# A change to a kernel

A Trainium2 kernel in raw Bass. Each change is traced through the code before it is run; then its result is given, and at the end why.

## The inputs

From the reference program:

~~~python
D_MODEL = 2048
BATCH = 1
SEQ = 256
DEPTH = 2
D_MIX = D_MODEL
HEAD_DIM = 128
N_HEADS_A = 8
N_HEADS_B = 8
D_A = N_HEADS_A * HEAD_DIM
D_B = N_HEADS_B * HEAD_DIM
IDX_HEADS = 16
IDX_DIM = 64
TOPK_MAX = 256
Q_BLOCK = 128
RET_CHUNK = 128
N_BUCKETS = 32
MAX_EXACT = 16
MAX_DISTANCE = 128
ROPE_BASE = 10000.0
EPS = 1e-6
IN_SIZES = (D_A, HEAD_DIM, HEAD_DIM, D_A, IDX_HEADS * IDX_DIM, IDX_DIM, IDX_HEADS, D_B, D_B, D_B, D_B)
N_IN = 2 * D_A + 2 * HEAD_DIM + IDX_HEADS * IDX_DIM + IDX_DIM + IDX_HEADS + 4 * D_B
DEPTH_2 = 1
PLE_DIM = 256
D_CONV = D_MODEL // 2
CONV_K = 3
D_REC = D_MODEL // 2
HG_HEAD_DIM = 128
HG_HEADS = D_REC // HG_HEAD_DIM
HG_VDIM = D_REC // HG_HEADS
CHUNK = 64
LB_FLOOR = 1e-30
IN_SPLITS = [D_CONV, D_CONV, D_CONV, D_CONV,
             D_REC, D_REC, D_REC, D_REC,
             D_MODEL, D_MODEL]
IN_COLS = sum(IN_SPLITS)
_drawn_inputs = setup_inputs
def setup_inputs(seed=0):
    out = dict(first_inputs(seed))
    for name, value in second_inputs(seed + 1).items():
        if name != "x":
            out[name + "_2"] = value
    return out
def setup_inputs(seed=0):
    import zlib
    import numpy as np
    out = dict(_drawn_inputs(seed))
    spreads = {}
    factors = {'q_norm_gain': 8.0,
     'k_norm_gain': 8.0,
     'ret_norm_gain': 4.968,
     'norm_mix_g_2': 4.236,
     'hg_norm_g_2': 64.0,
     'ple_norm_g_2': 64.0,
     'final_norm_g_2': 7.743,
     'p_2': 8.0,
     'w_ple_gate_2': 8.0,
     'w_ple_proj_2': 8.0}
    for name, (base, spread) in spreads.items():
        noise = np.random.default_rng([zlib.crc32(name.encode()), seed]).standard_normal(out[name].shape)
        drawn = base * np.exp(spread * noise) if base else spread * noise
        out[name] = __import__('jax').numpy.asarray(drawn.astype(out[name].dtype))
    for name, factor in factors.items():
        out[name] = (out[name] * factor).astype(out[name].dtype)
    return out
~~~

## The kernel

This version passes the check below. Parts that the changes do not touch are left out, as marked.

~~~python
from contextlib import ExitStack, contextmanager
import math
import numpy as np
import concourse.bass as bass
# ... lines 5 to 10 stand in the diff
ACT = mybir.ActivationFunctionType
AX = mybir.AxisListType.X
ds = bass.ds
P = 128
D = 2048
S = 256
M = S // P
KT = D // P
DEPTH = 2
HD = 128
NH = 8
# ... lines 22 to 24 left out
NB = 32
EXACT, MAXD = 16, 128
EPS = 1e-6
SCALE = HD ** -0.5
CH = 512
QA = 0
KA = QA + DA
VA = KA + HD
GA = VA + HD
# ... lines 34 to 40 left out
N_IN = GB + DA
NCH = N_IN // CH
TAIL = N_IN - NCH * CH
IN2 = 6 * D
C_ID = 0
# ... lines 46 to 59 left out
    _at += _k
# ... lines 61 to 66 stand in the diff
    k = np.zeros((P, C_N), np.float32)
# ... lines 68 to 90 left out
    def __init__(self, eng, sem, start=0):
        self.eng, self.sem, self.n, self.i, self.per, self.base = eng, sem, start, None, 0, 0
# ... lines 93 to 95 left out
    def skip(self, n):
        self.n += n
    def ahead(self, n):
        v = self.next(n)
        self.n -= n
        return v
@contextmanager
def loop(eng, turns, per):
    with eng.Fori(0, turns) as i:
        for s, n in per.items():
            s.i, s.per, s.base, s.n = i, n, s.n, 0
        yield i
        for s, n in per.items():
            assert s.n == n, (s.sem, s.n, n)
            s.i, s.n, s.base = None, s.base + turns * n, 0
def bc(ap, n):
    return ap.unsqueeze(len(ap.shape)).broadcast_to([*ap.shape, n])
def build(nc, x, c, positions, rel_bias, norm_gain, w_mod, b_mod, w_in, q_norm_gain, k_norm_gain, ret_norm_gain,
# ... lines 114 to 116 left out
    with ctx:
        def sb(name, shape, dt=F32):
            return ctx.enter_context(nc.sbuf_tensor(name, shape, dt))
        def sem(name):
            return ctx.enter_context(nc.semaphore(name))
        xres = sb("xres", [P, M, D])
        ht_hi = sb("ht_hi", [P, KT, S], F32R)
        ht_lo = sb("ht_lo", [P, KT, S], F32R)
        proj = sb("proj", [P, M, 8192])
        raw = sb("raw", [P, RAW, 4, CH])
# ... lines 127 to 132 left out
        modc = sb("modc", [P, DEPTH * 48])
        acol = sb("acol", [P, DEPTH * KT])
# ... lines 135 to 139 left out
        st = sb("st", [P, 64])
# ... lines 141 to 143 left out
        ident = kst[:, C_ID:C_ID + P]
        maskt = kst[:, C_MASK:C_MASK + 2 * P]
        eps = kst[:, C_EPS:C_EPS + 1]
# ... lines 147 to 156 stand in the diff
        pcol_i = proj[:, 1, 7168:7170].bitcast(I32)
        pcol = proj[:, 1, 7170:7172]
# ... lines 159 to 164 stand in the diff
            return vcol[:, V1[n][0] + i:V1[n][0] + i + k]
        def v2(n, i=0, k=1):
            return vcol[:, P + V2[n][0] + i:P + V2[n][0] + i + k]
        bias = scr[:, 0:3072].rearrange("p (h k) -> p h k", h=NH)
# ... lines 169 to 173 left out
        ttmp2 = scr[:, 5632:6144].rearrange("p (b t) -> p b t", b=2)
# ... lines 175 to 193 left out
        def level_views(dst, src):
            for n in range(LEVELS):
                h = 64 >> n
                dv, sv = (a.rearrange("p (n two t) -> p n two t", two=2, t=h) for a in (dst[:, n, :], src))
# ... lines 198 to 204 stand in the diff
        tps = ctx.enter_context(nc.psum_tensor("tps", [P, 2, CH], F32))
        sps = ctx.enter_context(nc.psum_tensor("sps", [P, 2, CH], F32))
# ... lines 207 to 210 left out
        s_x = sem("s_x")
# ... lines 212 to 219 left out
        raw_read = sem("raw_read")
# ... lines 221 to 228 left out
        mod_taken = sem("mod_taken")
# ... lines 230 to 234 left out
        s_levels = sem("s_levels")
# ... lines 236 to 241 stand in the diff
        onehot_used = sem("onehot_used")
# ... lines 243 to 248 left out
        rstd_ready = sem("rstd_ready")
        turn_in = sem("turn_in")
        turned = sem("turned")
        turn_hi = sem("turn_hi")
        turn_lo = sem("turn_lo")
# ... lines 254 to 327 left out
        wm = [ktiles(w_mod[l]) for l in range(DEPTH)]
        wi = [ktiles(w_in[l]) for l in range(DEPTH)]
        wo = [ktiles(w_out[l]) for l in range(DEPTH)]
# ... lines 331 to 333 left out
        def full(w):
            return lambda j, col, n: w[:, 4 * j:4 * j + 4, ds(col, n)]
        def two(j, col, n):
# ... lines 337 to 342 stand in the diff
            free = Seen(sp, raw_read)
            sp.dma_start(kst[:, :], consts).then_inc(s_const, 16)
            sp.dma_start(vcol[0:96, 0:P], b_mod.rearrange("l (k p) -> (l k) p", p=P)).then_inc(s_vec, 16)
            sp.dma_start(vcol[96:128, 0:P], norm_gain.rearrange("l (k p) -> (l k) p", p=P)).then_inc(s_vec, 16)
# ... lines 347 to 355 left out
            def pieces(src, col, n, width=CH, kts=4):
                for j in range(RAW):
                    sp.wait_ge(raw_read, free.next(2))
                    sp.dma_start(raw[:, j, 0:kts, 0:width], src(j, col, width)).then_inc(raw_landed[j], 16)
            def with_mod(src, col, mod, mod_col):
                for j in range(4):
                    for n, (w, at) in enumerate(((src, col), (mod, mod_col))):
                        slot = (2 * j + n) % RAW
                        sp.wait_ge(raw_read, free.next(2))
# ... lines 365 to 390 stand in the diff
            with loop(sp, 4, {free: 8}) as i:
                pieces(two, i * CH, CH)
# ... lines 393 to 404 left out
        def _(pe):
# ... lines 406 to 411 left out
# ... lines 412 to 419 stand in the diff
                        pe.wait_ge(turn_lo, t_lo.next())
# ... lines 421 to 429 stand in the diff
                            if x < 7 and 2 * x + 2 >= turning:
                                turn_pair(x + 1)
                            if x == 7:
                                pe.wait_ge(turn_lo, t_lo.ahead(2))
# ... lines 434 to 436 left out
                        for u, kt in enumerate(kts):
                            for m in range(M):
                                hi_m, lo_m = (a[:, kt, m * P:(m + 1) * P] for a in (ht_hi, ht_lo))
                                start, stop = x % group == 0 and u == 0, x % group == group - 1 and u == len(kts) - 1
                                o = acc[:, buf, m, 0:width]
                                pe.matmul(o, hi_m, w_hi[:, slot, u, 0:width], start=start, stop=False)
# ... lines 443 to 469 stand in the diff
                with loop(pe, n, {t_in: 2, t_lo: 2}):
                    for b in range(2):
                        pe.wait_ge(turn_in, t_in.next())
                        pe.wait_ge(turn_lo, t_lo.next())
                        for m in range(M):
                            tr = pe.transpose(tps[:, b, m * P:(m + 1) * P], xn[:, b, m, :], ident)
                        tr.then_inc(turned, 1)
            pe.wait_ge(s_vec, 16 * 11)
            pe.wait_ge(s_const, 16)
# ... lines 479 to 496 stand in the diff
                                   start=True, stop=True)
                mm.then_inc(keys_spread, 1)
            def look_up(n):
                if n == 16:
                    pe.wait_ge(bias_ready, 1)
                pe.wait_ge(onehot_ready, n + 1)
                w, g0 = (S, 2 * n) if n < 16 else (P, 4 * (n - 16))
                for e in range(CH // w):
                    c = KPG * NH * (g0 + e)
                    for m in range(w // P):
                        o = bias_cols[m][:, c:c + KPG * NH]
                        mm = pe.matmul(o, onehot[:, n % 2, e * w + m * P:e * w + (m + 1) * P], rb_diag,
                                       start=True, stop=True)
                mm.then_inc(onehot_used, 1)
            pe.wait_ge(buckets_ready, 1)
            pe.wait_ge(pick_ready, 1)
# ... lines 513 to 526 stand in the diff
# ... lines 527 to 560 left out
            def gate_and_keys(l, x):
                if x == 4:
                    pe.wait_ge(mod_taken, 1 + 12 * (l + 1))
                    pe.transpose(tps[0:KT, 0, 0:P], modc[:, l * 48 + 32:l * 48 + 48], ident).then_inc(gate_turned, 1)
                if x == 10:
                    pe.wait_ge(gate_rows, gt.next())
                    pe.wait_ge(k_ready, kr.next())
                    for m in range(M):
                        tr = pe.transpose(tps[:, 0, S + m * P:S + (m + 1) * P], xn[:, 1, m, :], ident)
                    tr.then_inc(k_turned, 1)
            def heads(t, x, first):
# ... lines 572 to 577 stand in the diff
                        for m in range(M):
                            tr = pe.transpose(tps[:, b, m * P:(m + 1) * P], xn[:, b, m, :], ident)
                        tr.then_inc(qn_turned, 1)
# ... lines 581 to 591 left out
                    if x % 8 == 7:
# ... lines 593 to 596 left out
                        pe.matmul(sps[:, b, P:S], pt[:, b, S:S + P], v[1], start=False,
# ... lines 598 to 603 stand in the diff
                        pe.wait_ge(rot_done, rd.next())
                        for w, col in enumerate((QB, KB)):
# ... lines 606 to 617 left out
                    if n == 4:
# ... lines 619 to 623 left out
                        pe.matmul(sps[:, b, P:S], rst[:, b, S:S + P], v[1], start=False,
# ... lines 625 to 638 stand in the diff
# ... lines 639 to 706 left out
        def _(act):
# ... lines 708 to 721 left out
            def link(ins):
# ... lines 723 to 738 stand in the diff
                        if x % halves == 0:
                            act.wait_ge(raw_landed[j], landed[j].next(16))
# ... lines 741 to 755 left out
                        if side:
                            side(t, x, first)
# ... lines 758 to 771 stand in the diff
                               **kw).then_inc(turn_hi, 1)
            xr = Seen(act, x_ready, 2)
            rsum = Seen(act, row_summed)
            def row_squares(g, at):
                for m in range(M):
                    act.activation(proj[:, m, at + g * CH:at + (g + 1) * CH], xres[:, m, g * CH:(g + 1) * CH], ACT.Square,
                                   accum_out=st[:, 56 + 4 * m + g:57 + 4 * m + g]).then_inc(squares_ready, 1)
            def row_root():
                act.wait_ge(row_summed, rsum.next())
                act.activation(st[:, 2:4], st[:, 0:2], ACT.Sqrt, bias=eps, scale=1.0 / D).then_inc(root_ready, 1)
            act.wait_ge(vec_turned, 1)
            link(act.activation(vcol[:, :], tps[:, 0, 0:P + NV2], ACT.Copy))
            act.activation(v2("c", 0, KT), v2("c", 0, KT), ACT.Silu).then_inc(vec_ready, 1)
# ... lines 785 to 791 stand in the diff
                    act.wait_ge(onehot_used, n - 1)
                act.activation(o, key_cols[:, n % 2, :], ACT.Abs, bias=kst[:, C_NB:C_NB + 1]).then_inc(spread_read, 1)
                act.wait_ge(spread_read, n + 1)
                act.activation(o, o, ACT.Relu, bias=ones, scale=-1.0).then_inc(onehot_ready, 1)
                if n == 16 or n == 17:
                    act.wait_ge(onehot_used, 16)
                    act.activation(bias[:, :, (n - 16) * P:(n - 15) * P],
                                   bias_cols[n - 16].rearrange("p (k h) -> p h k", h=NH), ACT.Copy).then_inc(bias_ready, 1)
# ... lines 800 to 809 stand in the diff
            gtu, grd, gout = Seen(act, gate_turned), Seen(act, gate_rows), Seen(act, gate_out)
            def to_proj(width=CH, func=ACT.Copy, base=0, step=CH):
                def evac(g, b):
# ... lines 813 to 815 left out
            for l in range(DEPTH):
# ... lines 817 to 882 left out
                def retention(u):
# ... lines 884 to 896 left out
                    if u % 6 == 3 and u >= 9:
                        act.wait_ge(ret_var, rvar.next())
                        act.activation(st[:, 0:4], mv[:, :, 1], ACT.Sqrt, bias=eps).then_inc(ret_root, 1)
                down6, down4, down2 = (to_proj(base=a * CH, step=-CH) for a in (6, 4, 2))
# ... lines 901 to 911 stand in the diff
                      prior=(up12, 1))
                def last_pair_and_gates(t, x, first):
# ... lines 914 to 917 left out
                    if first and x == 1:
                        retention(27)
                    if first and x == 4:
# ... lines 921 to 927 stand in the diff
            row_root()
# ... lines 929 to 1008 left out
        def _(dve):
# ... lines 1010 to 1020 left out
            def link(ins):
                ins.then_inc(dve_link, 1)
                dve.wait_ge(dve_link, linked.next())
# ... lines 1024 to 1039 stand in the diff
                                          raw[:, j, 2 * (x % halves):2 * (x % halves) + 2, 0:width],
                                          w_hi[:, x % SPL, :, 0:width].bitcast(F32), ALU.subtract).then_inc(raw_read, 1)
                        own.skip(1)
                        if turning is not None and first and turning <= 2 * x < 16:
                            for k in (2 * x, 2 * x + 1):
# ... lines 1045 to 1056 stand in the diff
                        if side:
                            side(t, x, first)
                body(0, True)
                if turns > 1:
# ... lines 1061 to 1086 stand in the diff
                else:
# ... lines 1088 to 1099 left out
            r = dve.tensor_scalar(bucket, rel, 0.0, float(EXACT), ALU.max, ALU.min)
# ... lines 1101 to 1107 stand in the diff
            dve.wait_ge(vec_ready, 1)
            lp = v2("lb_param_2", 0, NH)
            dve.tensor_tensor(lb_t[:, 0, :], lp, lp, ALU.subtract).then_inc(lb_stats, 1)
# ... lines 1111 to 1118 stand in the diff
                for u in range(2):
                    if q or u:
                        dve.wait_ge(raw_read, own.ahead(0))
# ... lines 1122 to 1131 stand in the diff
                dve.wait_ge(mod_summed, m_sum.next())
                dve.tensor_tensor(modc[:, ds(cm * 4, 4)], tps[:, 1, 0:4], vcol[:, ds(V1["b_mod"][0] + cm * 4, 4)],
# ... lines 1134 to 1145 stand in the diff
                link(r)
# ... lines 1147 to 1158 left out
            def lower_bound():
# ... lines 1160 to 1165 left out
                link(dve.tensor_scalar(lbc[:, NH:2 * NH], lb_t[:, 1, :], 1e-30, None, ALU.max))
# ... lines 1167 to 1180 stand in the diff
            gar, xfree, mbr = Seen(dve, ga_ready), Seen(dve, x_ready), Seen(dve, idx_causal)
            mbd = Seen(dve, mb_ready)
            mtk = Seen(dve, mod_taken, 1)
            for l in range(DEPTH):
# ... lines 1185 to 1246 left out
                def outputs(col):
                    for b in range(2):
                        dve.wait_ge(probs_ready, prb.next())
                        link(dve.reciprocal(st[:, 52 + 2 * b:54 + 2 * b], st[:, 48 + 2 * b:50 + 2 * b]))
                        dve.wait_ge(heads_out, ho.next())
                        for m in range(M):
                            g = proj[:, m, ds(col + b * HD, HD)]
                            r = dve.scalar_tensor_tensor(g, sps[:, b, m * P:(m + 1) * P], st[:, 52 + 2 * b + m:53 + 2 * b + m],
                                                         g, ALU.mult, ALU.mult)
                        r.then_inc(y_ready, 1)
# ... lines 1257 to 1269 left out
                def retention(u):
# ... lines 1271 to 1288 left out
                    if u % 6 == 4 and u >= 10:
                        dve.wait_ge(ret_root, rrt.next())
                        link(dve.reciprocal(st[:, 4:8], st[:, 0:4]))
                        for n in range(4):
                            col = VB + (2 * (u // 6 - 1) + n // 2) * HD
# ... lines 1294 to 1313 stand in the diff
                gar.skip(1)
                def gated(g, b):
# ... lines 1316 to 1322 left out
                def last_pair(t, x, first):
                    if first and x == 0:
# ... lines 1325 to 1331 stand in the diff
            bsc = hb.rearrange("p (m t) -> p m t", m=M)
# ... lines 1333 to 1426 left out
            def embedding(g, b):
                e = proj[:, :, g * CH:(g + 1) * CH]
                ins = dve.tensor_tensor(e, acc[:, b, :, :], e, ALU.mult)
# ... lines 1430 to 1441 left out
        def _(pool):
# ... lines 1443 to 1446 left out
            def link(ins):
                ins.then_inc(pool_link, 1)
                pool.wait_ge(pool_link, linked.next())
# ... lines 1450 to 1456 left out
            def turn(n, make):
                with loop(pool, n, {xfree: 2}) as i:
                    for b in range(2):
                        pool.wait_ge(turned, xfree.next())
                        make(xn[:, b, :, :], 2 * i + b).then_inc(turn_in, 1)
# ... lines 1462 to 1469 left out
                                       pattern=[[-1, (m + 1) * P]], channel_multiplier=1).then_inc(done, 1)
# ... lines 1471 to 1477 stand in the diff
                    r = pool.tensor_copy(xn[:, 0, :, 64 * e:64 * e + 64], proj[:, :, KI:KI + ID])
# ... lines 1479 to 1489 left out
                pool.wait_ge(rstd_ready, rstd.next())
# ... lines 1491 to 1497 stand in the diff
# ... lines 1498 to 1599 left out
~~~

## The check

Each version is built for the chip and then run in the instruction-level simulator with its race detector on. The run must end, and the outputs must be finite and agree with the reference within bounds. A version can fail by a data race, a semaphore race, a deadlock, NaN or inf, wrong values, a read of memory that it has not written, or a refusal by the build. The simulator fills memory that was never written with NaN and refuses most reads of bytes that still belong to an earlier tile.

## Change 1, to the kernel above

~~~diff
--- before.py
+++ after.py
@@ -5,6 +5,7 @@
 from concourse import mybir
 F32 = mybir.dt.float32
 F32R = mybir.dt.float32r
+BF16 = mybir.dt.bfloat16
 I32 = mybir.dt.int32
 U8 = mybir.dt.uint8
 ALU = mybir.AluOpType
@@ -61,6 +62,8 @@
 NV2 = _at
 LEVELS = 7
 KPG = P // NB
+CHUNKS = [6, 5, 4, 3, 2, 1, 0, 7, 8, 9, 10, 11, 12, 13]
+MODS = [(1, 2, 3, 4, 5, 8, 9, 10, 11, 16, 17, 18), (1, 2, 3, 4)]
 RAW = 4
 SPL = 4
 def constants():
@@ -147,10 +150,13 @@
         ones = kst[:, C_MASK + P:C_MASK + P + 1]
         ones128 = kst[:, C_MASK + P:C_MASK + 2 * P]
         macc = scr[:, 3072:5120].rearrange("p (b e n) -> p b e n", b=2, e=2)
+        macc_h = proj[:, :, 6144:7168].rearrange("p e (b n) -> p b e n", b=2)
+        xs = proj[:, :, 0:D]
         onehot = proj[:, 0, 5632:6656].rearrange("p (b n) -> p b n", b=2)
         rb_diag = proj[:, 0, 5600:5600 + KPG * NH]
-        key_pick = proj[:, 1, 0:P * NB]
+        key_pick = proj[:, 1, 4096:4096 + P * NB // 2].bitcast(BF16)
         bucket = proj[:, 0, 6656:7040]
+        bucket_b = proj[:, 0, 5376:5568].bitcast(BF16)
         rel = proj[:, 0, 7040:7424]
         prow_i = proj[:, 1, 6656:6912].bitcast(I32)
         prow = proj[:, 1, 6912:7168]
@@ -159,6 +165,8 @@
         ang = proj[:, 1, 7172:7300].rearrange("p (m d) -> p m d", m=M)
         ang_n = proj[:, 1, 7300:7428].rearrange("p (m d) -> p m d", m=M)
         lb_t = proj[:, 1, 7428:7444].rearrange("p (a h) -> p a h", a=2)
+        def xt(k, n=1):
+            return proj[:, k // 8, D + k % 8 * S:D + (k % 8 + n) * S]
         def one(ap, k):
             return ap[:, k:k + 1]
         def v1(n, i=0, k=1):
@@ -198,7 +206,7 @@
                 yield (n, (dv[:, :, 0, :], sv[:, :, 0, :]), (dv[:, :, 1, :], sv[:, :, 1, :]),
                        sv[:, :, 0, h - 1:h].broadcast_to([P, S // (2 * h), h]))
         def of_layer(l):
-            return lambda k: (one(acol, l * KT + k), one(modc, l * 48 + k))
+            return lambda k: (one(acol, l * KT + k), one(modc, l * 48 + k), l == 0)
         def of_outputs(l):
             return lambda k: (None if k < NH else v2("ret_norm_gain", l * NH + k - NH), None)
         acc = ctx.enter_context(nc.psum_tensor("acc", [P, 2, M, CH], F32))
@@ -236,6 +244,9 @@
         rb_zeroed = sem("rb_zeroed")
         buckets_ready = sem("buckets_ready")
         pick_ready = sem("pick_ready")
+        xs_ready = sem("xs_ready")
+        xt_turned = sem("xt_turned")
+        xt_ready = sem("xt_ready")
         keys_spread = sem("keys_spread")
         spread_read = sem("spread_read")
         onehot_ready = sem("onehot_ready")
@@ -337,6 +348,8 @@
             return (wa2 if j < 2 else wb2)[:, 4 * (j % 2):4 * (j % 2) + 4, ds(col, n)]
         REC, GATES, CONV = 4096, 8192, 0
         W2_PARTS = [(REC, 8), (GATES, 8), (CONV, 2), (CONV + 1024, 6)]
+        def pair_mods(l, k):
+            return tuple(tuple(c for c in (0, 1) if k + 2 * t + c in MODS[l]) for t in range(2))
         block = ctx.enter_context(nc.Block())
         @block.sync
         def _(sp):
@@ -365,26 +378,16 @@
                         sp.dma_start(raw[:, slot, :, :], w(j, at, CH)).then_inc(raw_landed[slot], 16)
             with loop(sp, 8, {free: 8}) as i:
                 pieces(full(wm[0]), i * CH, CH)
-            with loop(sp, 4, {free: 16}) as i:
-                with_mod(full(wi[0]), i * -CH + 6 * CH, full(wm[0]), 2 * D + i * CH)
-            with loop(sp, 2, {free: 16}) as i:
-                with_mod(full(wi[0]), i * -CH + 2 * CH, full(wm[1]), i * CH)
-            with loop(sp, 2, {free: 16}) as i:
-                with_mod(full(wi[0]), i * (7 * CH), full(wm[1]), 2 * CH + i * CH)
-            with loop(sp, 6, {free: 8}) as i:
-                pieces(full(wi[0]), 8 * CH + i * CH, CH)
-            pieces(full(wi[0]), NCH * CH, CH, width=TAIL)
-            with loop(sp, 4, {free: 16}) as i:
-                with_mod(full(wo[0]), i * CH, full(wm[1]), 4 * CH + i * CH)
-            with loop(sp, 4, {free: 16}) as i:
-                with_mod(full(wi[1]), i * -CH + 6 * CH, full(wm[1]), 2 * D + i * CH)
-            with loop(sp, 3, {free: 8}) as i:
-                pieces(full(wi[1]), i * -CH + 2 * CH, CH)
-            with loop(sp, 7, {free: 8}) as i:
-                pieces(full(wi[1]), 7 * CH + i * CH, CH)
-            pieces(full(wi[1]), NCH * CH, CH, width=TAIL)
-            with loop(sp, 4, {free: 8}) as i:
-                pieces(full(wo[1]), i * CH, CH)
+            n = 8
+            for l in range(DEPTH):
+                for k, g in enumerate(CHUNKS + [NCH] + [0, 1, 2, 3]):
+                    if k in MODS[l]:
+                        with_mod(full(wi[l] if k <= NCH else wo[l]), g * CH, full(wm[n // 12]), n % 12 * CH)
+                        n += 1
+                    elif k <= NCH:
+                        pieces(full(wi[l]), g * CH, CH, width=TAIL if g == NCH else CH)
+                    else:
+                        pieces(full(wo[l]), g * CH, CH)
             for col, n in W2_PARTS:
                 with loop(sp, n, {free: 8}) as i:
                     pieces(full(wi2), col + i * CH, CH)
@@ -412,8 +415,8 @@
             lo = Seen(pe, raw_read, 8)
             taken = Seen(pe, acc_taken)
             t_in, t_lo = Seen(pe, turn_in), Seen(pe, turn_lo)
-            def gemm(turns, halves, group, width=CH, side=None, side_per=None, mods=0, drain=True,
-                     turning=None):
+            def gemm(turns, halves, group, width=CH, side=None, side_per=None, mods=((), ()), late=None, drain=True,
+                     turning=None, turned_x=False):
                 def turn_pair(p):
                     for k in (2 * p, 2 * p + 1):
                         pe.wait_ge(turn_in, t_in.next())
@@ -421,9 +424,15 @@
                         for m in range(M):
                             tr = pe.transpose(tps[:, k % 2, m * P:(m + 1) * P], xn[:, k % 2, m, :], ident)
                         tr.then_inc(turned, 1)
+                assert turns <= 2 or not mods[1]
+                m_base = mod_n[0]
                 def body(t, first):
+                    own_mods, m0 = (mods[0], m_base) if first else (mods[1], m_base + len(mods[0]))
                     for x, (slot, kts) in enumerate(halves):
                         buf = x // group % 2
+                        if turned_x and first and x < 8:
+                            t_lo.skip(2)
+                            pe.wait_ge(turn_lo, t_lo.ahead(2))
                         if turning is not None and first and x < 8:
                             if x == 0 and turning == 0:
                                 turn_pair(0)
@@ -443,27 +452,35 @@
                                 pe.matmul(o, hi_m, w_lo[:, slot, u, 0:width], start=False, stop=False)
                                 mm = pe.matmul(o, lo_m, w_hi[:, slot, u, 0:width], start=False, stop=stop)
                         mm.then_inc(split_used, 1)
-                        if x // 8 < mods and x % 8 == 7:
+                        n_mod = m0 + sum(c < x // 8 for c in own_mods)
+                        if x // 8 in own_mods and x % 8 == 7 and late is None:
                             pe.wait_ge(raw_read, lo.next(2))
-                            mod_sums(x // 8 % 2)
-                        elif x // 8 < mods and x % 2:
+                            mod_sums(macc, n_mod % 2)
+                        elif x // 8 in own_mods and x % 2:
                             lo.skip(2)
+                        if late is not None and x % 8 == 3 and (x // 8 - 1 in own_mods or (x < 8 and not first and mods[0])):
+                            mod_sums(late, (n_mod - 1) % 2)
                         if side:
                             side(t, x, first)
                 if drain:
                     pe.wait_ge(acc_taken, taken.ahead(2))
-                per = {taken: len(halves) // group, lo: len(halves) + 8 * mods}
-                if mods:
-                    per[m_taken] = mods
+                per = {taken: len(halves) // group, lo: len(halves) + 8 * len(mods[1])}
+                if mods[1]:
+                    per[m_taken] = len(mods[1])
                 if turns == 1:
                     body(0, True)
-                elif side or turning is not None:
+                elif side or turning is not None or mods[0]:
                     body(0, True)
                     with loop(pe, turns - 1, {**per, **(side_per or {})}) as i:
                         body(i + 1, False)
                 else:
                     with loop(pe, turns, per) as i:
                         body(i, False)
+                mod_n[0] += len(mods[0]) + (turns - 1) * len(mods[1])
+                if late is not None and mods[0]:
+                    pe.wait_ge(raw_read, lo.ahead(0))
+                    mod_sums(late, (mod_n[0] - 1) % 2)
+            mod_n = [8]
             def chunk_halves(n):
                 return [(h % SPL, (2 * h, 2 * h + 1)) for h in range(8)] * n
             def turn(n):
@@ -479,18 +496,18 @@
             pe.transpose(tps[:, 0, 0:P], vcol[:, 0:P], ident)
             pe.transpose(tps[:, 0, P:P + NV2], xn[0:NV2, 0, 0, :], ident[0:NV2, 0:NV2]).then_inc(vec_turned, 1)
             m_taken = Seen(pe, mod_taken)
-            def mod_sums(b):
+            def mod_sums(src, b):
                 pe.wait_ge(mod_taken, m_taken.next())
                 for j in range(4):
                     for e in range(2):
-                        mm = pe.matmul(tps[:, 1, j:j + 1], macc[:, b, e, j * P:(j + 1) * P], ones,
+                        mm = pe.matmul(tps[:, 1, j:j + 1], src[:, b, e, j * P:(j + 1) * P], ones,
                                        start=e == 0, stop=e == 1)
                 mm.then_inc(mod_summed, 1)
             def spread_keys(n):
                 if n >= 2:
                     pe.wait_ge(spread_read, n - 1)
                 w, g0 = (S, 2 * n) if n < 16 else (P, 4 * (n - 16))
-                b_t = bucket[:, 0:S] if n < 16 else bucket[:, S:S + P]
+                b_t = bucket_b[:, 0:S] if n < 16 else bucket_b[:, S:S + P]
                 for e in range(CH // w):
                     at = P * (g0 + e)
                     mm = pe.matmul(key_cols[:, n % 2, e * w:(e + 1) * w], key_pick[:, at:at + P], b_t,
@@ -513,14 +530,25 @@
             pe.wait_ge(s_rb, 16 * KPG)
             spread_keys(0)
             for i in range(8):
-                for n in range(6 * i, 6 * i + 6):
-                    if n < 24:
-                        if n < 23:
-                            spread_keys(n + 1)
-                        look_up(n)
+                for n in range(3 * i, 3 * i + 3):
+                    if n < 23:
+                        spread_keys(n + 1)
+                    look_up(n)
                 pe.wait_ge(raw_read, lo.next(8))
-                mod_sums(i % 2)
+                mod_sums(macc, i % 2)
+                if i == 2:
+                    pe.wait_ge(xs_ready, 2 * M)
+                if i >= 2 and i < 6:
+                    for k in range(4 * i - 8, 4 * i - 4, 2):
+                        if k:
+                            pe.wait_ge(xt_ready, k // 2)
+                        for e in range(2):
+                            for m in range(M):
+                                c = e * S + m * P
+                                tr = pe.transpose(tps[:, 0, c:c + P], xs[:, m, (k + e) * P:(k + e + 1) * P], ident)
+                        tr.then_inc(xt_turned, 1)
             pe.wait_ge(bias_ready, 3)
+            pe.wait_ge(xt_ready, KT // 2)
             ktt, dots = Seen(pe, kt_ready), Seen(pe, dots_used, 0)
             qit = Seen(pe, qit_ready)
             qn, qtr, prb, ptr, yr = (Seen(pe, s) for s in (qn_ready, qt_ready, probs_ready, pt_ready, y_ready))
@@ -572,6 +600,8 @@
                 if first and x == 0:
                     pe.wait_ge(kt_ready, ktt.next())
                     pe.wait_ge(mod_taken, m_taken.ahead(1))
+                if x % 8 == 5:
+                    pe.wait_ge(mod_taken, m_taken.ahead(1))
                 for b in range(2):
                     if x % 8 == 0:
                         pe.wait_ge(qn_ready, qn.next())
@@ -598,6 +628,8 @@
                                   stop=True).then_inc(heads_out, 1)
             def retention(l, u):
                 p, n = u // 6, u % 6
+                if u == 0:
+                    pe.wait_ge(mod_taken, m_taken.ahead(1))
                 for b in range(2):
                     h = 2 * p + b
                     if n == 0:
@@ -625,14 +657,15 @@
                                   stop=True).then_inc(ret_out, 1)
             for l in range(DEPTH):
                 pe.wait_ge(mod_taken, m_taken.ahead(1))
-                gemm(1, chunk_halves(2), 8, mods=2, turning=0)
-                gemm(1, chunk_halves(2), 8, mods=2, side=index_start, drain=False)
-                gemm(1, chunk_halves(2), 8, mods=2 * (l == 0), side=index, drain=False)
-                gemm(1, chunk_halves(2), 8, mods=2 * (l == 0), side=lambda t, x, first: gate_and_keys(l, x), drain=False)
-                gemm(2, chunk_halves(2), 8, side=heads, side_per={a: 4 for a in (qn, qtr, prb, ptr, yr)}, drain=False)
+                gemm(1, chunk_halves(2), 8, mods=pair_mods(l, 0), **({"turned_x": True} if l == 0 else {"turning": 0}))
+                gemm(1, chunk_halves(2), 8, mods=pair_mods(l, 2), side=index_start, drain=False)
+                gemm(1, chunk_halves(2), 8, mods=pair_mods(l, 4), side=index, drain=False)
+                gemm(1, chunk_halves(2), 8, mods=pair_mods(l, 6), side=lambda t, x, first: gate_and_keys(l, x), drain=False)
+                gemm(2, chunk_halves(2), 8, mods=pair_mods(l, 8), late=macc_h, side=heads,
+                     side_per={a: 4 for a in (qn, qtr, prb, ptr, yr)}, drain=False)
                 gemm(1, chunk_halves(2), 8, side=lambda t, x, first: retention(l, x), drain=False)
                 gemm(1, chunk_halves(1), 8, width=TAIL, side=lambda t, x, first: retention(l, 16 + x), drain=False)
-                gemm(2, chunk_halves(2), 8, mods=2 * (l == 0), turning=0)
+                gemm(2, chunk_halves(2), 8, mods=pair_mods(l, 15), turning=0)
             hin, hx1, hx2, hat_r, haxr, hyr = (Seen(pe, s) for s in (hg_in, hg_x1, hg_x2, hg_at, hg_axr, hg_y))
             def hgrn_scores():
                 pe.wait_ge(hg_x1, hx1.next())
@@ -723,16 +756,17 @@
                 ins.then_inc(act_link, 1)
                 act.wait_ge(act_link, linked.next())
             linked = Seen(act, act_link)
-            def split(turns, nh, group, width=CH, halves=2, evac=None, side=None, side_per=None, mods=0,
+            def split(turns, nh, group, width=CH, halves=2, evac=None, side=None, side_per=None, mods=((), ()),
                       prior=None, flush=True, turning=None, scales=None):
                 gb = nh // group
                 def take(g, b):
                     act.wait_ge(split_used, results.next(group))
                     evac(g, b)
                 def body(t, first):
+                    own_mods = mods[0] if first else mods[1]
                     for x in range(nh):
                         j = x // halves % RAW
-                        if x // 8 < mods:
+                        if x // 8 in own_mods:
                             j = 2 * j % RAW
                             if x % halves == 0:
                                 landed[j + 1].skip(16)
@@ -758,14 +792,17 @@
                 body(0, True)
                 if turns > 1:
                     per = {slot_free: nh, results: nh if evac else 0, **(side_per or {})}
-                    per.update({s: 16 * nh // (RAW * halves) + 16 * mods for s in landed})
+                    per.update({s: 16 * nh // (RAW * halves) + 16 * len(mods[1]) for s in landed})
                     with loop(act, turns - 1, per) as i:
                         body(i + 1, False)
                 if not evac:
                     results.skip(turns * nh)
                 elif flush:
                     take(turns * gb - 1, (turns * gb - 1) % 2)
-            def turn_tile(k, scale, bias):
+            def turn_tile(k, scale, bias, in_place=False):
+                if in_place:
+                    act.activation(ht_hi[:, k, :], xt(k), ACT.Identity, scale=scale, bias=bias).then_inc(turn_hi, 1)
+                    return
                 act.wait_ge(turned, t_out.next())
                 kw = {n: v for n, v in (("scale", scale), ("bias", bias)) if v is not None}
                 act.activation(ht_hi[:, k, :], tps[:, k % 2, 0:S], ACT.Copy if bias is None else ACT.Identity,
@@ -785,7 +822,26 @@
             act.wait_ge(lb_stats, 1)
             act.activation(lb_t[:, 1, :], lb_t[:, 0, :], ACT.Exp).then_inc(lb_exp, 1)
             act.wait_ge(s_const, 16)
+            act.wait_ge(s_x, 16)
+            for g in range(4):
+                row_squares(g, 0)
+            def turned_rows(k):
+                act.wait_ge(xt_turned, k // 2 + 1)
+                act.activation(xt(k, 2), tps[:, 0, :], ACT.Copy).then_inc(xt_ready, 1)
+            def scaled_rows():
+                act.wait_ge(rstd_ready, 1)
+                for m in range(M):
+                    for e in range(2):
+                        act.activation(xs[:, m, e * 1024:(e + 1) * 1024], xres[:, m, e * 1024:(e + 1) * 1024], ACT.Copy,
+                                       scale=st[:, 22 + m:23 + m]).then_inc(xs_ready, 1)
             for n in range(24):
+                if n == 3:
+                    row_root()
+                if n == 6:
+                    scaled_rows()
+                if n in (10, 13, 16, 19):
+                    for k in (0, 2):
+                        turned_rows(4 * (n - 10) // 3 + k)
                 o = onehot[:, n % 2, :]
                 act.wait_ge(keys_spread, n + 1)
                 if n >= 2:
@@ -800,10 +856,7 @@
             act.wait_ge(onehot_used, 24)
             act.activation(bias[:, :, 2 * P:3 * P], bias_cols[0].rearrange("p (k h) -> p h k", h=NH),
                            ACT.Copy).then_inc(bias_ready, 1)
-            act.wait_ge(s_x, 16)
-            for g in range(4):
-                row_squares(g, 0)
-            row_root()
+            act.wait_ge(xt_ready, KT // 2)
             rr, ktn, qtn, dr = (Seen(act, s) for s in (sums_ready, k_turned, qi_turned, dots_ready))
             qnt, mx, pbt = Seen(act, qn_turned, 2), Seen(act, max_ready), Seen(act, probs_turned)
             rqt_t, rout, rvar = Seen(act, rqk_turned), Seen(act, ret_out), Seen(act, ret_var)
@@ -901,11 +954,11 @@
                 ends = to_proj(base=0, step=7 * CH)
                 up8, up12 = to_proj(base=8 * CH), to_proj(base=12 * CH)
                 act.wait_ge(scale_ready, l + 1)
-                split(1, 16, 8, evac=down6, mods=2, flush=False, turning=0, scales=of_layer(l))
-                split(1, 16, 8, evac=down4, mods=2, side=index_keys, prior=(down6, 1), flush=False)
-                split(1, 16, 8, evac=down2, mods=2 * (l == 0), side=index, prior=(down4, 1), flush=False)
-                split(1, 16, 8, evac=ends, mods=2 * (l == 0), side=norms, prior=(down2, 1), flush=False)
-                split(2, 16, 8, evac=up8, side=heads, side_per={qnt: 4, mx: 4, pbt: 4}, prior=(ends, 1), flush=False)
+                split(1, 16, 8, evac=down6, mods=pair_mods(l, 0), flush=False, turning=0, scales=of_layer(l))
+                split(1, 16, 8, evac=down4, mods=pair_mods(l, 2), side=index_keys, prior=(down6, 1), flush=False)
+                split(1, 16, 8, evac=down2, mods=pair_mods(l, 4), side=index, prior=(down4, 1), flush=False)
+                split(1, 16, 8, evac=ends, mods=pair_mods(l, 6), side=norms, prior=(down2, 1), flush=False)
+                split(2, 16, 8, evac=up8, mods=pair_mods(l, 8), side=heads, side_per={qnt: 4, mx: 4, pbt: 4}, prior=(ends, 1), flush=False)
                 probs_columns()
                 split(1, 16, 8, evac=up12, side=lambda t, x, first: retention(x), prior=(up8, 3), flush=False)
                 split(1, 8, 8, width=TAIL, evac=to_proj(TAIL, base=NCH * CH), side=lambda t, x, first: retention(16 + x),
@@ -921,7 +974,7 @@
                         act.wait_ge(gate_out, gout.next(16))
                         act.dma_start(proj[:, 0, 0:D], gates[l * KT:(l + 1) * KT, :].rearrange("k p -> (k p)")
                                       .partition_broadcast(P)).then_inc(gate_bc, 16)
-                split(2, 16, 8, mods=2 * (l == 0), side=last_pair_and_gates, turning=0, scales=of_outputs(l))
+                split(2, 16, 8, mods=pair_mods(l, 15), side=last_pair_and_gates, turning=0, scales=of_outputs(l))
             for g in range(4):
                 act.wait_ge(x_ready, xr.next())
                 row_squares(g, D)
@@ -1024,16 +1077,21 @@
             hi = Seen(dve, hi_ready)
             results = Seen(dve, split_used, SPL)
             t_hi, t_lo = Seen(dve, turn_hi), Seen(dve, turn_lo)
-            def split(turns, nh, group, width=CH, halves=2, evac=None, side=None, side_per=None, mods=0,
-                      prior_mod=False, keep_mod=False, turning=None, scales=None):
+            def split(turns, nh, group, width=CH, halves=2, evac=None, side=None, side_per=None, mods=((), ()),
+                      late=None, turning=None, scales=None):
                 gb = nh // group
                 def take(g, b):
                     dve.wait_ge(split_used, results.next(group))
                     evac(g, b)
+                assert turns <= 2 or not mods[1]
+                m_base, take_at = mod_at[0], 3 if late is None else 4
+                left = mod_left[0]
                 def body(t, first):
+                    own_mods, m0 = (mods[0], m_base) if first else (mods[1], m_base + len(mods[0]))
                     for x in range(nh):
                         j = x // halves % RAW
-                        if x // 8 < mods:
+                        n_mod = m0 + sum(c < x // 8 for c in own_mods)
+                        if x // 8 in own_mods:
                             j = 2 * j % RAW
                         dve.wait_ge(hi_ready, hi.next())
                         dve.tensor_tensor(w_lo[:, x % SPL, :, 0:width],
@@ -1045,12 +1103,10 @@
                                 turn_tile(k, *(scales(k) if scales else (None, None)))
                         if x % halves == 0:
                             m_land[j].skip(16)
-                        if mods and x % 8 == 3 and not (first and x < 8):
-                            mod_take(t * mods + x // 8 - 1 + mod_at[0])
-                        if prior_mod and first and x == 3:
-                            mod_take(mod_at[0] - 1)
-                        if x // 8 < mods and x % 2:
-                            mod_piece(x // 8 % 2, x % 8 // 2, j + 1)
+                        if x % 8 == take_at and (x // 8 - 1 in own_mods or (x < 8 and (left if first else 1 in mods[0]))):
+                            mod_take(n_mod - 1)
+                        if x // 8 in own_mods and x % 2:
+                            mod_piece(macc if late is None else late, n_mod % 2, x % 8 // 2, j + 1)
                         if evac and x % group == min(3, group - 1) and not (first and x < group):
                             g = x // group - 1
                             take(t * gb + g, g % 2)
@@ -1061,26 +1117,26 @@
                     per = {hi: nh, results: nh if evac else 0, **(side_per or {})}
                     if evac in owners:
                         per.update(owners[evac])
-                    per.update({s: 16 * nh // (RAW * halves) + 16 * mods for s in m_land})
-                    per[own] = nh + 8 * mods
-                    if mods:
-                        per.update({m_free: mods, m_sum: mods})
+                    per.update({s: 16 * nh // (RAW * halves) + 16 * len(mods[1]) for s in m_land})
+                    per[own] = nh + 8 * len(mods[1])
+                    if mods[1]:
+                        per.update({m_free: len(mods[1]), m_sum: len(mods[1])})
                     with loop(dve, turns - 1, per) as i:
                         body(i + 1, False)
                 if evac:
                     take(turns * gb - 1, (turns * gb - 1) % 2)
                 else:
                     results.skip(turns * nh)
-                mod_at[0] += turns * mods
-                if mods and not keep_mod:
-                    mod_take(mod_at[0] - 1)
+                mod_at[0] += len(mods[0]) + (turns - 1) * len(mods[1])
+                mod_left[0] = nh // 8 - 1 in (mods[0] if turns == 1 else mods[1])
             owners = {}
-            def turn_tile(k, scale, bias):
+            def turn_tile(k, scale, bias, in_place=False):
                 dve.wait_ge(turn_hi, t_hi.next())
                 b, h, o = k % 2, ht_hi[:, k, :].bitcast(F32), ht_lo[:, k, :]
                 if bias is not None:
                     dve.wait_ge(turn_lo, t_lo.next())
-                    link(dve.tensor_scalar(ttmp2[:, b, :], tps[:, b, 0:S], scale, bias, ALU.mult, ALU.add))
+                    src = xt(k) if in_place else tps[:, b, 0:S]
+                    link(dve.tensor_scalar(ttmp2[:, b, :], src, scale, bias, ALU.mult, ALU.add))
                     r = dve.tensor_tensor(o, ttmp2[:, b, :], h, ALU.subtract)
                 elif scale is not None:
                     r = dve.scalar_tensor_tensor(o, tps[:, b, 0:S], scale, h, ALU.mult, ALU.subtract)
@@ -1101,7 +1157,8 @@
             for j in range(1, NB - EXACT):
                 link(r)
                 thr = math.ceil(EXACT * (MAXD / EXACT) ** (j / (NB - EXACT)))
-                r = dve.scalar_tensor_tensor(bucket, rel, float(thr), bucket, ALU.is_ge, ALU.add)
+                r = dve.scalar_tensor_tensor(bucket_b if j == NB - EXACT - 1 else bucket, rel, float(thr), bucket,
+                                             ALU.is_ge, ALU.add)
             r.then_inc(buckets_ready, 1)
             dve.wait_ge(s_levels, 16)
             dve.tensor_copy(lvm[:, :, :], scr[:, 5376:6016].rearrange("p (n t) -> p n t", t=P))
@@ -1111,8 +1168,8 @@
             m_free, m_sum = Seen(dve, mod_summed), Seen(dve, mod_summed, 2)
             m_land = [Seen(dve, s) for s in raw_landed]
             own = Seen(dve, raw_read, 8)
-            mod_at = [8]
-            def mod_piece(b, q, slot):
+            mod_at, mod_left = [8], [False]
+            def mod_piece(to, b, q, slot):
                 if q == 0:
                     dve.wait_ge(mod_summed, m_free.next())
                 dve.wait_ge(raw_landed[slot], m_land[slot].next(16))
@@ -1122,10 +1179,10 @@
                     for e in range(2):
                         kt = 4 * q + 2 * u + e
                         if q == 0 and u == 0:
-                            r = dve.tensor_scalar(macc[:, b, e, :], raw[:, slot, 2 * u + e, :], v2("c", kt), None, ALU.mult)
+                            r = dve.tensor_scalar(to[:, b, e, :], raw[:, slot, 2 * u + e, :], v2("c", kt), None, ALU.mult)
                         else:
-                            r = dve.scalar_tensor_tensor(macc[:, b, e, :], raw[:, slot, 2 * u + e, :], v2("c", kt),
-                                                         macc[:, b, e, :], ALU.mult, ALU.add)
+                            r = dve.scalar_tensor_tensor(to[:, b, e, :], raw[:, slot, 2 * u + e, :], v2("c", kt),
+                                                         to[:, b, e, :], ALU.mult, ALU.add)
                     r.then_inc(raw_read, 1)
                     own.skip(1)
             def mod_take(cm):
@@ -1134,12 +1191,16 @@
                                   ALU.add).then_inc(mod_taken, 1)
             root, accs = Seen(dve, root_ready), Seen(dve, acc_taken, 2)
             sqr = Seen(dve, squares_ready)
-            def row_scale():
+            def row_sum():
                 dve.wait_ge(squares_ready, sqr.next(8))
                 dve.tensor_reduce(st[:, 0:2], st[:, 56:64].rearrange("p (m g) -> p m g", m=M), AX, ALU.add)\
                    .then_inc(row_summed, 1)
+            def row_inverse():
                 dve.wait_ge(root_ready, root.next())
                 dve.reciprocal(st[:, 22:24], st[:, 2:4]).then_inc(rstd_ready, 1)
+            def row_scale():
+                row_sum()
+                row_inverse()
             def angles():
                 for m in range(M):
                     r = dve.tensor_scalar(ang[:, m, :], kst[:, C_INV:C_INV + HD // 2], pcol[:, m:m + 1], None, ALU.mult)
@@ -1167,14 +1228,15 @@
             def mod_turn(i, first=False):
                 for b in range(2):
                     for q in range(4):
-                        mod_piece(b, q, q)
+                        mod_piece(macc, b, q, q)
                         if q == 1 and not (first and b == 0):
                             mod_take(2 * i + b - 1)
+                    if first and b == 0:
+                        row_sum()
             mod_turn(0, first=True)
-            with loop(dve, 2, {m_free: 2, m_sum: 2, own: 16, **{s: 32 for s in m_land}}) as i:
+            row_inverse()
+            with loop(dve, 3, {m_free: 2, m_sum: 2, own: 16, **{s: 32 for s in m_land}}) as i:
                 mod_turn(i + 1)
-            row_scale()
-            mod_turn(3)
             mod_take(7)
             rl, sc, lbr, prb, ho = (Seen(dve, s) for s in (relu_ready, scores_ready, lb_ready, probs_ready, heads_out))
             du, rsr, rtk, rrt = Seen(dve, dots_used, 1), Seen(dve, rs_ready), Seen(dve, ret_taken, 2), Seen(dve, ret_root)
@@ -1294,20 +1356,27 @@
                             r = dve.tensor_scalar(proj[:, n % 2, col:col + HD], ro[:, n // 2, n % 2, :], mv[:, n, 0:1],
                                                   st[:, 4 + n:5 + n], ALU.subtract, ALU.mult)
                         r.then_inc(yb_ready, 2)
-                mods = 2 * (l == 0)
-                split(1, 16, 8, mods=2, keep_mod=True, turning=0, scales=of_layer(l))
+                split(1, 16, 8, mods=pair_mods(l, 0), turning=0, scales=of_layer(l))
                 if l == 0:
                     dve.wait_ge(s_const, 16)
                     angles()
                     lower_bound()
-                split(1, 16, 8, mods=2, prior_mod=True, keep_mod=True)
+                split(1, 16, 8, mods=pair_mods(l, 2))
                 link(dve.memset(idx, 0.0))
-                split(1, 16, 8, mods=mods, side=index, prior_mod=True, keep_mod=l == 0)
-                split(1, 16, 8, mods=mods, side=norms_and_selection, prior_mod=l == 0, keep_mod=l == 0)
+                split(1, 16, 8, mods=pair_mods(l, 4), side=index)
+                split(1, 16, 8, mods=pair_mods(l, 6), side=norms_and_selection)
                 dve.wait_ge(ga_ready, gar.next())
-                split(2, 16, 8, side=heads, side_per={sc: 4, lbr: 4, prb: 4, ho: 4, linked: 8}, prior_mod=l == 0)
-                outputs(GA + 2 * HD)
-                split(1, 16, 8, side=lambda t, x, first: retention(x))
+                split(2, 16, 8, mods=pair_mods(l, 8), late=macc_h, side=heads,
+                      side_per={sc: 4, lbr: 4, prb: 4, ho: 4, linked: 8})
+                def last_outputs(t, x, first):
+                    if x == 0 and l == 0:
+                        mod_take(mod_at[0] - 1)
+                        mod_left[0] = False
+                    if x == 1:
+                        outputs(GA + 2 * HD)
+                    retention(x)
+                mod_left[0] = False
+                split(1, 16, 8, side=last_outputs)
                 split(1, 8, 8, width=TAIL, side=lambda t, x, first: retention(16 + x))
                 retention(24)
                 accs.skip(8)
@@ -1325,7 +1394,10 @@
                         retention(26)
                     if first and x == 1:
                         retention(28)
-                split(2, 16, 8, evac=gated, mods=2 * (l == 0), side=last_pair, turning=0, scales=of_outputs(l))
+                split(2, 16, 8, evac=gated, mods=pair_mods(l, 15), side=last_pair, turning=0, scales=of_outputs(l))
+                if mod_left[0]:
+                    mod_take(mod_at[0] - 1)
+                    mod_left[0] = False
                 accs.skip(4)
             row_scale()
             hsg, hln, hwr, har, hrt = (Seen(dve, s) for s in (hg_sig, hg_ln, hg_w, hg_a, hg_rstd))
@@ -1471,7 +1543,8 @@
             xs = Seen(pool, acc_taken, 2)
             for l in range(DEPTH):
                 pool.wait_ge(rstd_ready, rstd.next())
-                turn(KT // 2, x_tile)
+                if l:
+                    turn(KT // 2, x_tile)
                 pool.wait_ge(acc_taken, accs.next(3))
                 pool.wait_ge(turned, xfree.ahead(2))
                 for e in range(2):
@@ -1491,7 +1564,7 @@
                 pool.wait_ge(mb_ready, mbr.next(2))
                 pool.wait_ge(k_turned, ktn.next(2))
                 if l == 0:
-                    pool.wait_ge(mod_taken, 1 + 16)
+                    pool.wait_ge(mod_taken, 1 + 13)
                     pool.wait_ge(bias_ready, 3)
                 with loop(pool, 2, {qnf: 4, lbf: 4}) as i:
                     for n in range(4):
~~~

### Trace

1. The hunks in order, facts only.
 - `BF16`, `CHUNKS`, `MODS`: new chunk order and which chunks carry a modulation (mod) piece.
 - Views: `macc_h` at proj columns 6144:7168, `xs` 0:2048, `xt` 2048:4096. `key_pick` moves to proj[:,1,4096:6144] as bf16, and `bucket_b` takes proj[:,0,5376:5568].
 - `of_layer` returns a third item. Semaphores `xs_ready`, `xt_turned`, `xt_ready` are new.
 - sync: the DMA loops become one unrolled list.
 - PE: `gemm` takes tuple `mods`, `late`, `turned_x`. Setup does three lookups per mod plus transposes of `xs`. heads and retention gain waits on `mod_taken`.
 - ACT: row squares, root, scaled rows and `xt` copies move into setup; `turn_tile` gains `in_place`.
 - DVE: mod bookkeeping by `mod_left`, bf16 bucket, `row_sum`/`row_inverse`, outputs moved into a side.
 - Pool: no turn for layer 0; wait 1 + 16 becomes 1 + 13.

2. DMA order. MODS[0] has 12 entries, so n runs 8..19; MODS[1] gives 20..23. `wm[n // 12]`, `n % 12 * CH` reaches layer 1, column 11·512 at the end. k = 14 is the tail and carries no mod; k = 15..18 use `wo`. The consumers use `pair_mods` bases 0, 2, 4, 6, 8 and 15, the same k. A mod chunk uses slots 0..3 as w, mod, w, mod; DVE reads w halves x = 0, 1, then `mod_piece` at x = 1, so `raw_read` rises by 2 per DMA in issue order. This agrees with `free.next(2)`.

3. New views. `key_pick` is 4096 bf16, 2048 words, ending at 6144 before `prow_i` at 6656. `bucket_b` is 384 bf16 in 192 words, ending at 5568 before `rb_diag` 5600. Does every element get written? The last pass, j = 15, writes all of `bucket_b`, and `r.then_inc(buckets_ready, 1)` follows it. Buckets up to 31 are exact in bf16, and both matmul operands are now bf16. The Pool lines writing `key_pick` are left out, but go by that name.

4. Setup start. ACT issues eight squares into proj 0:2048, vacated by `key_pick`. DVE's `row_sum` sits after the first mod's pieces and waits for eight; ACT's `row_root` is at n == 3. Can ACT reach n = 3? n = 2 needs `keys_spread` 3 and `onehot_used` 1; PE issues `spread_keys(2)` before `look_up(1)`. PE needs no mod until look_up(2) is done. DVE's `mod_take(0)` needs PE's first `mod_sums`, then `row_inverse` raises `rstd_ready`; ACT waits for that only at n == 6. No cycle. The DMA of x is in lines left out.

5. Transposes. `xs_ready` gets M·2 = 4 and PE waits `2 * M` at i = 2. There k = 0 goes to tps bank 0, and k = 2 waits `xt_ready` 1. ACT must reach n == 10: n = 9 needs `keys_spread` 10 (issued before look_up(8)) and `onehot_used` 8. So `turned_rows(0)` runs, frees k = 2, and `turned_rows(2)` waits `xt_turned` 2. Middle, i = 4: k = 8 waits `xt_ready` 4; ACT at n == 16 copies 8 and 10 before it needs `keys_spread` 17. Last, i = 5: after look_up(17), k = 12 and 14 meet ACT n == 19, whose n = 18 had `keys_spread` 19 from before that lookup. `look_up(16)` waits `bias_ready` 1, produced by ACT n = 16 after `onehot_used` 16. No deadlock. Mod sums use bank 1, so ACT's bank-0 reads do not meet them.

6. Does anything write `xs` over squares out of order? The chain squares_ready, row_summed, root_ready, rstd_ready separates them.

7. Layer 0 turning. ACT waits `xt_ready` 8, then writes `ht_hi` from `xt(k)`. DVE reads `xt(k)` after `turn_hi`. PE skips 2 and waits `ahead(2)`; with two credits, as the buffered `next` calls imply, that means 2x + 2 low tiles finished. `turned` is neither raised nor consumed by PE, ACT or Pool, so their counts still agree. Chunk 6 lands at 3072, inside `xt`, but only after `split_used` shows eight halves done, which needed all 16 low tiles. That closes the overwrite.

8. Mods in single-turn gemms. pair 0 is ((1,), (0,1)); turns = 1 uses only (1,). n = 8 is summed at PE x = 15, and DVE takes it in the next split at x = 3 through `left`, with n_mod - 1 = 8. Pairs 2 and 4 give n = 9..12; 12 is taken in gemm 4 at x = 3, giving `mod_taken` 14. `gate_and_keys` needs 13 for layer 0 and 25 for layer 1 (23 taken in gemm 3 at x = 11). Both are met.

9. heads, base 13, mods ((0,1),(0,1)). DVE fills buffers 13%2 = 1, 0, then 1, 0. PE sums 13 at t0 x = 11, 14 at t1 x = 3, 15 at x = 11, 16 after the loop. Loop deltas: m_taken 2, m_sum 2, m_free 2, lo 16 + 16; all agree. The late sums have no wait of their own, but PE's per-half `raw_read` wait at x = 3 or 11 counts past all four earlier pieces, through `lo.skip(2)`. The last has `lo.ahead(0)`.

10. Who owns proj 6144:7168 then? Setup users have ended. Chunk 12 is evacuated in the next gemm, after `split_used` from matmuls behind the last `mod_sums`. The Trainium skill's tensor page says matmuls complete in program order, so the read precedes it. Pool's 1 + 13 matches `macc` being free after mod 12.

11. tps bank 1 in heads: mod sums at x = 3 write tps[:, 1, 0:4], while x = 0 transposes queries to both banks. Has ACT finished reading by then? The score lines with `qt_ready` (581 to 591) are left out, so the position is not fixed here. On the other side DVE takes at x = 4, and PE waits `mod_taken` at x = 5. After the end, retention u = 0 waits likewise. The PSUM page of the Trainium skill makes a same-bank overlap an error, so this spot is the riskiest.

12. `last_outputs` takes mod 16 at x = 0 and runs outputs at x = 1. `mod_left` is cleared before the split captures `left`, so there is no second take. PE's mod sum for 16 precedes its x = 0 matmul, so no wait circles. Retention's guard on sps is in lines left out.

13. Output gemm, mods ((1,), (0,1)): 17 at t0 x = 15, taken t1 x = 3; 18 taken x = 11; 19 by the closing `if mod_left[0]`. Loop counts are 2, 2 and lo 32. Layer 1 has none and clears.

14. The counts, buffer parities and wait chains agree throughout. The riskiest new access is the late sum into tps bank 1; its later side is closed by `if x % 8 == 5:` with the `mod_taken` wait, its earlier side rests on unprinted score lines. The forecast is a pass, with a race there as the main alternative.

Verdict before the run: it passes the check (chance of passing: 75 in 100).

### Result

The version passed the check. It also gave the right result on a Trainium2 chip.

## Why change 1 passed

A near version failed with a data race:

~~~text
RaceCondition: Single-core race (core 0)
READ(proj) without proper synchronization with prior op WRITE(proj) which is DVE instruction #575, but this READ is only synchronized with DVE instructions through #572.
Prior Instruction I-12798 : DVE TensorScalarPtr wait:S[raw_read]>=239 out=[dt.float32@proj_set+6144:[[16384, 128], [1, 512]]] in=[dt.float32@raw_set+7168:[[8192, 128], [1, 512]], dt.float32@vcol_set+142:[[236, 128], [1, 1]], dt.float32@proj_set+6144:[[16384, 128], [1, 512]]] op0=AluOpType.mult reverse0=False op1=AluOpType.add reverse1=False apply_transpose=False is_tensor_scalar_addr=False is_scalar_tensor_tensor=True is_tensor_tensor_scan=False negate_second_output=False 
[cut]
~~~

From that version to this one:

~~~diff
--- before.py
+++ after.py
@@ -479,4 +479,5 @@
                 mod_n[0] += len(mods[0]) + (turns - 1) * len(mods[1])
                 if late is not None and mods[0]:
+                    pe.wait_ge(raw_read, lo.ahead(0))
                     mod_sums(late, (mod_n[0] - 1) % 2)
             mod_n = [8]
~~~

The easiest place to break is the last late sum, after the head gemm. There PE reads `macc_h` for mod 16 with no further half of its own to wait on. DVE's last mod piece stands at x = 15, behind that half's subtraction: four instructions, with `r.then_inc(raw_read, 1)` after the second and the fourth. PE's wait for the half's low part covers only the subtraction. The piece's two increments are merely counted by `lo.skip(2)`, and `mod_sums` itself waits only on `mod_taken`.

`pe.wait_ge(raw_read, lo.ahead(0))` waits for that counted total, so all four writes are done before the matmuls read.

The near version lacks exactly this line. Its message has a read of proj synchronized through DVE #572, while #575 writes `proj_set+6144` from `raw_set+7168`. That source is slot 3, index 2, and the output is buffer 0, half e = 0: the third instruction of such a piece, three after #572. Mod 16 uses buffer 0. The reader is cut from the message; it is likely the last sum's matmul.

The earlier late sums, at x = 3 and x = 11, follow PE waits on later halves, which already cover their pieces. The rule, from the message, is that a read must be ordered after the write it consumes.

The trace in hindsight. Step 9 decided it: it found that the late sums lean on later `raw_read` waits and that the last one has `lo.ahead(0)`.

Step 9 is false in "The late sums have no wait of their own": `mod_sums` opens with `pe.wait_ge(mod_taken, m_taken.next())`. That wait does not cover the pieces.

Step 1 is false in "new chunk order": the removed loops also loaded chunks 6 down to 0 and then 7 to 13, so `CHUNKS` keeps the order and only the placing of the mods changes.

Step 14 gave the riskiest place to tps bank 1; the near run shows a race on `macc_h` instead.

Steps 3, 4, 11 and 12 rested partly on left-out lines (the pick writer, the load of x, the score code, the sps guard), and step 7 on a guess of "two credits". The pass settles these doubts for the simulator, and the correct chip result is the evidence there.

To carry over. When a consumer is moved to a later point in the loop, check the last trip separately: earlier trips may be ordered by later iterations' waits, and the final one must itself be ordered after the producer's last writes, here by a wait that counts the producer's last increments.
